# A change to a kernel

A Trainium2 kernel in raw Bass. Each change is traced through the code before it is run; then its result is given, and at the end why.

## The inputs

From the reference program:

~~~python
D_MODEL = 1024
BATCH = 1
SEQ = 512
DEPTH = 1
CHUNK = 128
RET_HEADS = 4
RET_DK = 128
RET_DV = 256
RET_QK_W = RET_HEADS * RET_DK
RET_V_W = RET_HEADS * RET_DV
SGU_GROUPS = 4
SGU_W = 1024
SGU_GW = SGU_W // SGU_GROUPS
D_FF = 2816
CONV_W = 3
ROPE_BASE = 10000.0
EPS = 1e-6
IN_SPLITS = (RET_QK_W, RET_QK_W, RET_V_W, RET_V_W, SGU_W, SGU_W, D_MODEL, D_MODEL)
IN_W = sum(IN_SPLITS)
HEAD_DIM = 64
A_HEADS = 8
A_KV_HEADS = 2
IDX_HEADS = 8
IDX_DIM = 64
TOPK_MAX = 256
B_HEADS = 8
B_KV_HEADS = 2
WINDOW = 128
Q_BLOCK = 128
D_FF_2 = 4 * D_MODEL
ROPE_THETA = 10000.0
RMS_EPS = 1e-6
LN_EPS = 1e-6
A_Q = A_HEADS * HEAD_DIM
A_KV = A_KV_HEADS * HEAD_DIM
IDX_Q = IDX_HEADS * IDX_DIM
B_Q = B_HEADS * HEAD_DIM
B_KV = B_KV_HEADS * HEAD_DIM
SPLIT_SIZES = (A_Q, A_KV, A_KV, IDX_Q, IDX_DIM, IDX_HEADS, B_Q, B_KV, B_KV, D_MODEL, D_MODEL)
D_IN = sum(SPLIT_SIZES)
_drawn_inputs = setup_inputs
def setup_inputs(seed=0):
    out = dict(first_inputs(seed))
    for name, value in second_inputs(seed + 1).items():
        if name != "x":
            out[name + "_2"] = value
    return out
def setup_inputs(seed=0):
    import zlib
    import numpy as np
    out = dict(_drawn_inputs(seed))
    spreads = {}
    factors = {'sgu_ln_b': 3.733,
     'b_spatial': 4.121,
     'conv_b': 3.042,
     'attn_norm_w_2': 8.0,
     'idx_k_norm_w_2': 8.0,
     'idx_k_norm_b_2': 8.0,
     'sinks_2': 41.012,
     'mlp_norm_w_2': 4.093,
     'final_norm_w_2': 8.05}
    for name, (base, spread) in spreads.items():
        noise = np.random.default_rng([zlib.crc32(name.encode()), seed]).standard_normal(out[name].shape)
        drawn = base * np.exp(spread * noise) if base else spread * noise
        out[name] = __import__('jax').numpy.asarray(drawn.astype(out[name].dtype))
    for name, factor in factors.items():
        out[name] = (out[name] * factor).astype(out[name].dtype)
    return out
~~~

## The kernel

This version passes the check below. Parts that the changes do not touch are left out, as marked.

~~~python
import concourse.bass as bass
from concourse import mybir
from contextlib import ExitStack
P = 128
D = 1024
S = 512
NT = S // P
KT = D // P
RET_H, RET_DK, RET_DV = 4, 128, 256
SGU_G = 4
FF = 2816
FB = FF // P
FF2 = 4096
HD = 64
HEADS, KV_HEADS = 8, 2
TOPK = min(256, S // 4)
EPS = 1e-6
NEG = -1.0e30
LOWEST = -3.0e38
STRIP = (2 * NT - 1) * P
IN1_G = 2 * RET_H * RET_DK + RET_H * RET_DV
IN1_U = IN1_G + RET_H * RET_DV
# ... lines 23 to 31 left out
IB_W = IN2_BQ - IN2_IQ2
PAIRS = 2 * NT * HEADS
TILE = [0, 1, 2, 3, 3, 2, 1, 0]
HEAD = [0, 4, 1, 5, 2, 6, 3, 7]
GA_IN = 7
GA_PARTS = 4 * (KT - GA_IN)
PARTS = [2 + 4 * n for n in range(GA_PARTS)] + [23 + n * 11 // 13 for n in range(13)] + [34, 34, 35]
A_T_AT = [2, 3, 4, 5, 6]
def part_of(n):
    if n < GA_PARTS:
        return 0, GA_IN + n // 4, n % 4, 4
    n -= GA_PARTS
    return 1, n // 2, n % 2, 2
def pair(kind, p):
    return [(kind, 2 * p), (kind, 2 * p + 1)] if 0 <= p < PAIRS // 2 else []
def attention_steps():
    steps = []
    for p in range(PAIRS // 2 + 4):
        step = []
# ... lines 51 to 57 left out
        if p > 4 * NT + 4 and p % 4 == 3:
            step.append(("o_split", p // 4 - 1))
        step += [("a_T", n) for n, at in enumerate(A_T_AT) if at == p]
        step += [("part", n) for n, at in enumerate(PARTS) if at == p]
        steps.append(step)
    return steps
def in_order(rank):
    return [e for step in ATTENTION for e in sorted(step, key=rank)]
def later(kind, ranks):
    steps = [[] for _ in range(len(ATTENTION) + 1)]
    for p, step in enumerate(ATTENTION):
        for e in sorted(step, key=lambda e: ranks[p % 2].get(e[0], 4)):
            steps[p + (e[0] == kind)].append(e)
    return [e for p, step in enumerate(steps)
            for e in sorted(step, key=lambda e: 3 if e[0] == kind else ranks[p % 2].get(e[0], 4))]
def has_ticket(kind, n):
    if kind == "part":
        return part_of(n)[2] == part_of(n)[3] - 1
    return kind not in ("values", "sums", "o_split")
ATTENTION = attention_steps()
EVENTS = [e for step in ATTENTION for e in step]
ACT_EVENTS = in_order(lambda e: {"logits": 0, "probs_T": 1, "out_T": 2, "o_split": 4}.get(e[0], 3))
DVE_EVENTS = later("out_T", {0: {"logits": 0, "probs_T": 1, "sums": 2}, 1: {"probs_T": 0, "sums": 1, "logits": 2}})
TICKETED = [e for e in EVENTS if has_ticket(*e)]
RETENTION = [("scores", 0), ("scores", 1), ("values", 0), ("scores", 2), ("values", 1),
             ("scores", 3), ("values", 2), ("values", 3)]
TICKETS = [("h1", 8), ("qkvg", 8), ("conv_cols", 1), ("spatial_T", 1), ("vg", 12), ("qk_T", 8), ("g_end", 4), ("ret", 24), ("sv", 8),
# ... lines 85 to 90 left out
UNITS = [("qkvg", 12), ("sv", 4), ("u", 4), ("a_ret", 4), ("y_ret", 4), ("a_sgu", 4), ("y_sgu", 4),
# ... lines 92 to 94 left out
def starts(parts):
    at, out = 0, {}
    for name, n in parts:
        out[name] = at
        at += n
    return out, at
T0, N_TICKETS = starts(TICKETS)
ROTATING, COLUMN_BANK, VALUES_BANK = 5, 5, 6
PROBS_B, PROBS_A = 8, 8
LATE_COLUMNS = ((1, KT - 2), (1, KT - 1))
def banks():
    out, rotating = [], 0
    for t in range(N_TICKETS):
        n = t - T0["attention"]
        if not 0 <= n < len(TICKETED):
            out.append(t % 8)
        elif TICKETED[n][0] == "part" and part_of(TICKETED[n][1])[:2] not in LATE_COLUMNS:
            out.append(COLUMN_BANK)
        else:
            out.append(rotating % ROTATING)
            rotating += 1
    return out
BANK = banks()
TURN = [BANK[:t].count(BANK[t]) for t in range(N_TICKETS)]
U0, N_UNITS = starts(UNITS)
UNIT = 2048
GIVEN = [0, *range(U0["out1"], N_UNITS)]
JOINT = {phase: U0[phase] + n - 2 for phase, n in (("out1", 4), ("down1", FB // 2), ("out2", 4))}
NEXT = {"out1": "up1", "down1": "kv_iq", "out2": "up2"}
def slot_tables():
    slot, free = {u: u % 2 for u in range(N_UNITS)}, {u: u for u in range(N_UNITS)}
    for phase, u in JOINT.items():
        slot[u], slot[u + 1] = (phase, 0), u % 2
        free[u], free[u + 1] = u - 1, u
        if phase in NEXT:
            slot[u + 2], slot[u + 3] = (u + 1) % 2, (phase, 1)
            free[u + 2], free[u + 3], free[u + 4] = u + 1, u + 1, u + 3
    return slot, free
SLOT, FREE = slot_tables()
def raw_count(u):
    return 32 * (u // 2 + u % 2)
def hi_count(u):
    return sum((v in GIVEN) == (u in GIVEN) for v in range(u + 1))
def event(kind, n):
    return T0["attention"] + TICKETED.index((kind, n))
def column_ticket(which, c):
    return event("part", next(n for n in range(len(PARTS)) if part_of(n)[:2] == (which, c) and has_ticket("part", n)))
B_KV = [T0["b_kv_0"], T0["b_kv_0"] + 1, T0["b_kv_1"], T0["b_kv_1"] + 1]
G_B = [T0["g_b_0"], T0["g_b_1"], T0["g_b_2"]] + [T0["g_b_3"] + n for n in range(5)]
G_A = [T0["g_a"] + c for c in range(GA_IN)] + [column_ticket(0, c) for c in range(GA_IN, KT)]
Y_B = [column_ticket(1, c) for c in range(KT)]
OTB_AT = 40
HI_AT = {1: U0["y_b"], GA_PARTS + 1: U0["y_b"] + 1, GA_PARTS + 9: U0["y_a"]}
def completion_order():
    order = list(range(N_TICKETS))
    for phase, h in (("out1", "h2"), ("down1", "h3"), ("out2", "h4")):
        o, h, k = T0[phase], T0[h], T0["kv_iq"]
        after = [o, o + 1, o + 2, o + 3, o + 4, h, h + 1, o + 5, o + 6, h + 2, h + 3, o + 7]
        if phase == "down1":
            after += [k, h + 4, h + 5, k + 1, h + 6, h + 7, k + 2, k + 3]
        for n, t in enumerate(after):
            order[t] = o + n
    return order
ORDER = completion_order()
FF2_Q = FF2 // 1024
PRODUCTS = ("A11 B11", "A12 B21", "S1 T1", "S2 T2", "S4 B22", "S3 T3", "A22 T4")
LOADS = ("B11", "B21", "B12", "B22")
CHAIN = {0: "a", 1: "b", 2: "c", 3: "a", 4: "c", 5: "a", 6: "a"}
OPENS = (0, 1, 2)
TO_X = ((0, 0), (0, 0), (2, 1), (0, 1), (0, 1), (2, 1), (2, 0))
VECTOR_LOW = 2
def second_mlp():
    up = [[("up", q, j) for j in range(4)] for q in range(FF2_Q)]
    down = [[("down", q, n) for n in range(7)] for q in range(FF2_Q)]
    out = up[0][2:] + up[1]
    for q in range(2, FF2_Q):
        out += down[q - 2] + up[q]
    return out + down[FF2_Q - 2] + down[FF2_Q - 1]
STREAM = second_mlp()
START = [STREAM.index(("down", q, 0)) for q in range(FF2_Q)]
RAW_SLOTS, W_SLOTS, A_SLOTS = 5, 3, 3
def low_count(v):
    by_vector = [kind == "down" and n == VECTOR_LOW for kind, _, n in STREAM]
    return by_vector[v], by_vector[:v + 1].count(by_vector[v])
def raw_places():
    free = [(None, s) for s in range(RAW_SLOTS)]
    place, turn, after, used = {}, {}, {}, [0] * RAW_SLOTS
    for v, (kind, q, j) in enumerate(STREAM):
        names = [j] if kind == "up" else LOADS if j == 0 else ()
        for name in names:
            freed, s = free.pop(0)
            used[s] += 1
            place[kind, q, name], turn[kind, q, name], after[kind, q, name] = s, used[s], freed
        if kind == "up":
            free.append((v, place[kind, q, j]))
        elif j >= 3:
            free.append((v, place[kind, q, {3: "B11", 4: "B22", 5: "B12", 6: "B21"}[j]]))
    return place, turn, after
PLACE, RAW_TURN, RAW_AFTER = raw_places()
HELD = {"B11": "B11", "B21": "B21", "B12": "B12", "B22": "B22", "T1": "B11", "T2": "B11", "T3": "B12", "T4": "B21"}
ADDS = ("T1", "T2", "T3", "T4")
TOKEN_SUMS = ("S3", "S1", "S2", "S4")
def tail_banks():
    out = []
    for kind, q, j in STREAM:
        for k in range(2):
            if kind == "up":
                out.append(2 + (2 * j + k) % 4)
            else:
                out.append({"a": 6 * (q % 2), "b": 2, "c": 4}[CHAIN[j]] + k)
    return out
TAIL_BANK = tail_banks()
class Count:
    def __init__(self, engine, sem):
        self.engine, self.sem, self.n = engine, sem, 0
    def up(self, instruction):
        instruction.then_inc(self.sem, 1)
        self.n += 1
    def wait(self):
        if self.n:
            self.engine.wait_ge(self.sem, self.n)
    def take(self, n=1):
        self.n += n
        self.engine.wait_ge(self.sem, self.n)
def two_blocks(nc: bass.Bass, a, out: bass.AP):
    f32 = mybir.dt.float32
    f32r = mybir.dt.float32r
    ALU = mybir.AluOpType
    ACT = mybir.ActivationFunctionType
    ctx = ExitStack()
    with ctx:
        BASE = (nc.sbuf_base + 31) // 32 * 32
        KB = 1024
        def at(name, shape, offset, dt=f32):
            return nc.alloc_sbuf_tensor_at(name, shape, dt, offset=int(BASE + offset))
# ... lines 230 to 245 left out
        A = small0 + 3776 + 832
# ... lines 247 to 336 left out
        tail_lo3 = at("tail_lo3", [P, UNIT], A + 32 * KB, f32r)
        a_hi = at("a_hi", [P, A_SLOTS, 4, S // 2], A + 64 * KB, f32r)
        a_lo = at("a_lo", [P, A_SLOTS, 4, S // 2], A + 76 * KB, f32r)
        s3 = at("s3", [P, 4, S // 2], 96 * KB)
        spare_at = {"out1": ((80, 88), (64, 72)), "down1": ((0, 8), (16, 24)), "out2": ((16, 24), (48, 56))}
        spare = {(phase, n): [at(f"{part}_{phase}_{n}", [P, UNIT], A + k * KB, f32r)
                              for part, k in zip(("spare_hi", "spare_lo"), pair)]
                 for phase, pairs in spare_at.items() for n, pair in enumerate(pairs)}
        def tail_raw_of(v):
            kind, q, j = STREAM[v]
            name = j if kind == "up" else HELD[PRODUCTS[j].split()[1]]
            return tail_raw[PLACE[kind, q, name]]
        def tail_slot(v):
            s = U0["up2"] % 2
            return [(w_hi[:, s, :], w_lo[:, s, :]), (tail_hi3[:, :], tail_lo3[:, :]),
                    (w_hi[:, 1 - s, :], w_lo[:, 1 - s, :])][v % W_SLOTS]
        def tokens_of(q, name):
            if name == "S3":
                return s3[:, :, :]
            k, t = {"A11": (0, 0), "S2": (0, 0), "A12": (1, 0), "S4": (1, 0), "A21": (0, 1), "S1": (0, 1),
                    "A22": (1, 1)}[name]
            return f2[q % 2][:, 4 * k:4 * k + 4, t * S // 2:(t + 1) * S // 2]
        def probs_of(s):
            return probs_b[:, s % PROBS_B, :] if s < NT * HEADS else probs_a[:, s % PROBS_A, :]
        def slot_of(u):
            s = SLOT[u]
            return (w_hi[:, s, :], w_lo[:, s, :]) if s in (0, 1) else [tile[:, :] for tile in spare[s]]
        ps = ctx.enter_context(nc.psum_tensor("ps", [P, 8, S], f32))
        def sem(name):
            return ctx.enter_context(nc.semaphore(name))
# ... lines 367 to 440 left out
        def bank(t):
            return ps[:, BANK[t], :]
        def await_psum(engine, t, i=0):
            engine.wait_ge(psum_ready, i * 8 + (ORDER[t] + 1))
        def await_evacuated(engine, t, i=0):
            engine.wait_ge(evacuated[BANK[t]], i + (TURN[t] + 1))
        def await_loaded(engine, kind, q, name):
            engine.wait_ge(tail_loaded[PLACE[kind, q, name]], 32 * RAW_TURN[kind, q, name])
        def await_low(engine, v):
            by_vector, n = low_count(v)
            engine.wait_ge(tail_low[by_vector], n)
        block = ctx.enter_context(nc.Block())
        @block.sync
        def _(sp):
            def load(u, src, k, i=0, per=0):
                if u >= 2 or per:
                    sp.wait_ge(unit_split, i * (2 * per) + 2 * (u - 1))
                if len(src.shape) == 4:
                    dst = raw[:, u % 2, :].rearrange("p (k h n) -> p k h n", k=k, h=2)
                    parts = [(dst[:, :, h, :], src[:, :, h, :]) for h in range(2)]
                else:
                    dst = raw[:, u % 2, 0:k * src.shape[2]].rearrange("p (k n) -> p k n", k=k)
                    parts = [(dst[:, h:h + k // 2, :], src[:, h:h + k // 2, :]) for h in (0, k // 2)]
                for h, (part, of) in enumerate(parts):
                    sp.dma_start(part, of).then_inc(raw_loaded[u % 2] if u or per else first_loaded[h], 16)
            def load_heads(u, src):
                sp.wait_ge(unit_split, 2 * (u - 1))
                dst = raw[:, u % 2, :].rearrange("p (k n) -> p k n", k=4)
                for g in range(KV_HEADS):
                    of = src[g * 4 * HD:(g + 1) * 4 * HD, :].rearrange("(k p) n -> p k n", p=HD)
                    sp.dma_start(dst[g * HD:(g + 1) * HD, :, :], of).then_inc(raw_loaded[u % 2], 16)
            def load_x(t):
                sp.dma_start(x[:, t, :], a["x"][0, t * P:(t + 1) * P, :]).then_inc(x_loaded[t], 16)
            load_x(0)
            load_x(1)
            def rows(name):
                return a[name].rearrange("(k p) n -> p k n", p=P)
            def wide(name, c, n=512):
                w = rows(name)
                return [w[:, h * 4:h * 4 + 4, c:c + n] for h in range(2)]
# ... lines 481 to 495 left out
            sp.dma_start(conv_rows[:, 3, :], a["conv_b"].rearrange("(j c) -> j c", c=P)).then_inc(tables_loaded, 16)
            for h, src in enumerate(wide("w_in", 512)):
                load(u + 2 + h, src, 4)
            with sp.Fori(1, 3) as i:
# ... lines 500 to 502 left out
            for b in range(2):
                for h, src in enumerate(wide("w_in", IN1_SV + b * 512)):
                    load(U0["sv"] + 2 * b + h, src, 4)
            def narrow(phase, name, c, n=4):
                for j in range(n):
                    load(U0[phase] + j, rows(name)[:, :, c + j * 256:c + j * 256 + 256], KT)
# ... lines 509 to 513 left out
            def long(phase, name, n, row0=0):
                w = rows(name)
                with sp.Fori(0, n // 2) as i:
                    for j in range(2):
                        load(U0[phase] + j, w[:, bass.ds(i * 4 + (row0 + 2 * j), 2), :], 2, i, 2)
                if n % 2:
                    load(U0[phase] + n - 1, w[:, row0 + 2 * n - 2:row0 + 2 * n, :], 2)
# ... lines 521 to 527 left out
            def load_wide2(phase, c, n=512):
                for h, src in enumerate(wide("w_in2", c, n)):
                    load(U0[phase] + h, src, 4)
            load_wide2("kv_iq", IN2_AK)
# ... lines 532 to 544 left out
            def load_tail(kind, q, name, src):
                freed, slot = RAW_AFTER[kind, q, name], PLACE[kind, q, name]
                if freed is None:
                    if slot < 2:
                        sp.wait_ge(unit_split, 2 * (U0["up2"] + slot + 1))
# ... lines 550 to 553 left out
                else:
                    await_low(sp, freed)
                    was, of, n = STREAM[freed]
                    if was == "down" and n in (3, 4):
                        sp.wait_ge(weights_added, 4 * of + (4 if n == 3 else 3))
                k = src.shape[1]
                dst = tail_raw[slot].rearrange("p (k n) -> p k n", k=k)
                for h in range(2):
                    half = slice(h * k // 2, (h + 1) * k // 2)
                    sp.dma_start(dst[:, half, :], src[:, half, :]).then_inc(tail_loaded[slot], 16)
            for kind, q, j in STREAM:
                if kind == "up":
                    c = q * 1024 + j * 256
# ... lines 567 to 578 left out
        def _(pool):
            def split(u, i=0, n=UNIT):
                s = u % 2
                hi, lo = slot_of(u)
                given = u in GIVEN
                if not given:
                    pool.wait_ge(raw_loaded[s], i * 32 + raw_count(u))
                    if u >= 2:
# ... lines 587 to 594 left out
            def split_all(u, end):
                if u % 2:
                    split(u)
                    u += 1
                with pool.Fori(0, (end - u) // 2) as i:
                    for s in range(2):
                        split(u + s, i)
                if (end - u) % 2:
                    split(end - 1)
# ... lines 604 to 618 left out
            for u in range(U0["out2"], U0["up2"]):
                split(u)
            for v in range(len(STREAM)):
                if low_count(v)[0]:
                    continue
                hi, lo = tail_slot(v)
# ... lines 625 to 630 left out
        def _(pe):
            h_in = Count(pe, h_made)
            def claim(t, i=0):
                if TURN[t]:
                    pe.wait_ge(evacuated[BANK[t]], i + TURN[t])
            def three(dst, a_hi, a_lo, b_hi, b_lo, start, stop, onto=False):
                first = nc.tensor.matmul(dst, a_hi, b_hi, start=start, stop=False, skip_group_check=onto)
                nc.tensor.matmul(dst, a_hi, b_lo, start=False, stop=False, skip_group_check=onto)
                return first, nc.tensor.matmul(dst, a_lo, b_hi, start=False, stop=stop, skip_group_check=onto)
            def weights(u, k, n, i=0, per=0, wait=True):
                if wait:
                    pe.wait_ge(unit_split, i * (2 * per) + 2 * (u + 1))
                pair = slot_of(u + per)
                return [w[:, 0:k * n].rearrange("p (k n) -> p k n", k=k) for w in pair]
# ... lines 645 to 663 left out
            def column(u, t, k, n, c, r_hi, r_lo, i=0, per=0, ready=None):
                hi, lo = weights(u, k, n, i, per, wait=c == 0)
                claim(t, i)
                for kk in range(k):
                    if ready:
                        ready(kk)
                    cc = slice(c * P, (c + 1) * P)
                    first, last = three(bank(t), hi[:, kk, cc], lo[:, kk, cc], r_hi[:, kk, :],
                                        r_lo[:, kk, :], kk == 0, kk == k - 1)
                    if c == 0 and kk == 0:
                        first.then_inc(unit_started, 1)
                last.then_inc(psum_ready, 1)
            def unit_T(u, t, k, n, r_hi, r_lo, i=0, per=0, ready=None):
                for c in range(n // P):
                    column(u, t + c, k, n, c, r_hi, r_lo, i, per, None if c else ready)
            def h1_transposes(tt, half):
                h_in.take()
                transposes(T0["h1"] + 4 * half + tt, [h_rows[:, 4 * half + n, tt * P:(tt + 1) * P] for n in range(4)])
# ... lines 682 to 756 left out
            def long(phase, n, l_hi, l_lo, ready, after=None):
                for j in range(n - 2):
                    unit_L(U0[phase] + j, T0[phase], 2 * j, l_hi, l_lo, j == 0, False, ready)
                if phase in JOINT:
                    last_two_L(U0[phase] + n - 2, T0[phase], 2 * n - 4, l_hi, l_lo, ready, after)
                else:
                    for j in range(n - 2, n):
                        unit_L(U0[phase] + j, T0[phase], 2 * j, l_hi, l_lo, False, j == n - 1, ready)
            def transposes(t, blocks, width=P):
                claim(t)
                for n, src in enumerate(blocks):
                    k = src.shape[0]
                    last = nc.tensor.transpose(ps[:, BANK[t], n * width:n * width + width], src, ident[0:k, 0:k])
                last.then_inc(psum_ready, 1)
            def h_transposes(phase, tt):
                h_in.take()
                for half in range(2):
                    transposes(T0[phase] + 2 * tt + half,
                               [h_rows[:, 4 * half + n, tt * P:(tt + 1) * P] for n in range(4)])
            def warm(t, n):
                for _ in range(n):
                    nc.tensor.matmul(bank(t), idle[:, 0:P], idle[:, P:P + S], start=True, stop=True)
            def await_h(phase, tt):
                for half in range(2):
                    await_evacuated(pe, T0[phase] + 2 * tt + half)
            def narrow(phase, r_hi, r_lo, ready=None):
                for j in range(4):
                    unit_T(U0[phase] + j, T0[phase] + 2 * j, KT, 256, r_hi, r_lo, ready=ready if j == 0 else None)
            def wide(phase, n=512):
                for h in range(2):
                    unit_N(U0[phase] + h, T0[phase], 4, n, 4 * h, h == 0, h == 1)
            def table_transposes():
                pe.wait_ge(tables_loaded, 16 * 9)
                transposes(T0["conv_cols"], [conv_rows[:, n, :] for n in range(4)], 2 * FB)
                transposes(T0["spatial_T"], [spatial[:, g, :] for g in range(SGU_G)])
# ... lines 792 to 872 left out
            def head_pairs(src, tt, t):
                transposes(t, [src[:, tt, r * P:(r + 1) * P] for r in range(4)])
            def await_tickets(base, n):
                for t in range(base, base + n):
                    await_evacuated(pe, t)
            def index_scores(tt):
                n = (tt + 1) * P
                for h in range(HEADS):
                    t = T0[f"index{tt}"] + h
                    claim(t)
                    r = slice(HD * (h % 2), HD * (h % 2) + HD)
                    nc.tensor.matmul(ps[:, BANK[t], 0:n], qT_a[r, h // 2, tt * P:(tt + 1) * P], kT_a[r, 0:n],
                                     start=True, stop=True).then_inc(psum_ready, 1)
            def gb_column(c):
                column(U0["g_b"] + c // 2, G_B[c], KT, 256, c % 2, hT_hi, hT_lo)
# ... lines 888 to 948 left out
            def swa_value(kb, g):
                return bkv[:, kb, P + g * HD:P + (g + 1) * HD]
            def dsa_value(kb, g):
                return kn[:, kb, P + g * HD:P + (g + 1) * HD]
# ... lines 953 to 1011 left out
            def claim_tail(e):
                b = TAIL_BANK[e]
                if b in TAIL_BANK[:e]:
                    pe.wait_ge(tail_taken, max(n for n in range(e) if TAIL_BANK[n] == b) + 1)
                else:
                    pe.wait_ge(evacuated[b], BANK.count(b))
                return ps[:, b, :]
            def up2_unit(v):
                hi, lo = [w.rearrange("p (k n) -> p k n", k=KT) for w in tail_slot(v)]
                await_low(pe, v)
                for c in range(2):
                    dst = claim_tail(2 * v + c)
                    cc = slice(c * P, (c + 1) * P)
                    for kk in range(KT):
                        first, last = three(dst, hi[:, kk, cc], lo[:, kk, cc], hT_hi[:, kk, :], hT_lo[:, kk, :],
                                            kk == 0, kk == KT - 1)
                        if c == 0 and kk == 0:
                            first.then_inc(tail_started, 1)
                    last.then_inc(tail_ready, 1)
            def down2_product(v, q, n):
                hi, lo = [w.rearrange("p (k n) -> p k n", k=4) for w in tail_slot(v)]
                s = (7 * q + n) % A_SLOTS
                await_low(pe, v)
                pe.wait_ge(a_lo_made, 7 * q + n + 1)
                for t in range(2):
                    dst = claim_tail(2 * v + t)
                    tok = slice(t * P, (t + 1) * P)
                    for kk in range(4):
                        first, last = three(dst, a_hi[:, s, kk, tok], a_lo[:, s, kk, tok], hi[:, kk, :], lo[:, kk, :],
                                            n in OPENS and kk == 0, kk == 3, n not in OPENS)
                        if t == 0 and kk == 0:
                            first.then_inc(tail_started, 1)
                    last.then_inc(tail_ready, 1)
            for at_v, (kind, q, j) in enumerate(STREAM):
                if kind == "up":
                    up2_unit(at_v)
                else:
                    down2_product(at_v, q, j)
        FIRST_ACT = [("square", 0), ("square", 1), ("high", 0), ("hT", 0, 0), ("high", 1), ("high", 2), ("square", 2),
                     ("hT", 1, 0), ("square", 3), ("hT", 2, 0), ("hT", 3, 0)] + [("hT", tt, 1) for tt in range(NT)]
        FIRST_DVE = [("rows", 0, 0), ("low", 0), ("hT", 0, 0), ("low", 1), ("rows", 1, 0), ("rows", 2, 0), ("hT", 1, 0),
                     ("rows", 3, 0), ("hT", 2, 0), ("rows", 0, 1), ("hT", 3, 0), ("rows", 1, 1), ("hT", 0, 1),
                     ("rows", 2, 1), ("hT", 1, 1), ("rows", 3, 1), ("hT", 2, 1), ("hT", 3, 1)]
        STEPS = [("A", 0), ("B", 0), ("A", 1), ("C", 0), ("B", 1), ("A", 2), ("C", 1), ("B", 2),
                 ("A", 3), ("C", 2), ("B", 3), ("C", 3)]
        @block.scalar
        def _(act):
# ... lines 1059 to 1063 left out
            def evacuate(t, dst, func, src=None):
                await_psum(act, t)
                nc.scalar.activation(dst, bank(t) if src is None else src, func).then_inc(evacuated[BANK[t]], 1)
            def give_hi(u, i=0, per=0, started=False, n=UNIT):
                s = u % 2
                act.wait_ge(raw_loaded[s], i * (16 * per) + raw_count(u))
                if started:
                    act.wait_ge(unit_started, FREE[u])
                nc.scalar.activation(slot_of(u)[0][:, 0:n], raw[:, s, 0:n], ACT.Copy).then_inc(hi_given, 1)
            def load_gain(n, src):
                act.dma_start(gain[:, n, :], src.partition_broadcast(P)).then_inc(gains_loaded, 16)
            def root_table():
                step.up(nc.scalar.activation(sq[:, 1:2], eps, ACT.Sqrt))
# ... lines 1077 to 1134 left out
            def decay_exp(h):
                act.wait_ge(decay_arg, h + 1)
                nc.scalar.activation(decay[:, h % 2, :], decay[:, h % 2, :], ACT.Exp).then_inc(decay_made, 1)
# ... lines 1138 to 1212 left out
            def up_unit(j, i=0):
                t = T0["up1"] + 2 * j
                if j >= 2 or not isinstance(i, int):
                    act.wait_ge(f_made, i * 4 + (j - 1))
                for c in range(2):
                    await_psum(act, t + c, i)
                    col = i * 4 + (j + c * FB)
                    nc.scalar.activation(taps[:, j % 2, c, :], bank(t + c), ACT.Identity,
                                         bias=conv[:, 3, bass.ds(col, 1)],
                                         scale=conv[:, 1, bass.ds(col, 1)]).then_inc(centre, 1)
                if j or not isinstance(i, int):
                    give_hi(U0["up1"] + j + 2, i, 4)
                await_evacuated(act, t, i)
# ... lines 1226 to 1241 left out
            boundary("norm", T0["down1"], T0["h3"])
            for n, name in enumerate(("ik_norm_w", "ik_norm_b")):
                act.dma_start(ik_gain[:, n, :], a[name].partition_broadcast(P)).then_inc(ik_gain_loaded, 16)
            def evacuate_pairs(t, dst):
                evacuate(t, dst.rearrange("p (r g d) -> p g r d", r=4, g=2), ACT.Copy,
                         bank(t).rearrange("p (g r d) -> p g r d", g=2, r=4))
            def evacuate_T(base, dst):
                for tt in range(NT):
                    evacuate(base + tt, dst[:, :, tt * P:(tt + 1) * P], ACT.Copy,
                             bank(base + tt).rearrange("p (r n) -> p r n", r=4))
            def index_positive(tt):
                n = (tt + 1) * P
                for h in range(HEADS):
                    s = (tt - 1) * HEADS + h
                    t = T0[f"index{tt}"] + h
                    await_psum(act, t)
                    if s >= HEADS:
                        act.wait_ge(hot, 2 * KT + s - HEADS + 1)
                    nc.scalar.activation(relu[:, h, 0:n], ps[:, BANK[t], 0:n],
                                         ACT.Relu).then_inc(evacuated[BANK[t]], 1)
            def evacuate_bkv(tt):
                evacuate(B_KV[tt], bkv[:, tt, :], ACT.Copy, ps[:, BANK[B_KV[tt]], 0:2 * P])
            def gate_b(c):
                evacuate(G_B[c], sig_b[:, c, :], ACT.Sigmoid)
# ... lines 1266 to 1373 left out
            root_table()
            for u in range(JOINT["out2"], U0["up2"] + 2):
                give_hi(u, started=True)
            boundary("plain", T0["out2"], T0["h4"])
            def tail_high(v):
                kind, q, j = STREAM[v]
                if kind == "up":
                    await_loaded(act, kind, q, j)
                else:
                    w = PRODUCTS[j].split()[1]
                    if w[0] == "B":
                        await_loaded(act, kind, q, w)
                    else:
                        act.wait_ge(weights_added, 4 * q + ADDS.index(w) + 1)
                if v < 2:
                    act.wait_ge(unit_started, U0["up2"] + 1)
                else:
                    act.wait_ge(tail_started, v - 1)
                nc.scalar.activation(tail_slot(v)[0], tail_raw_of(v), ACT.Copy).then_inc(tail_hi, 1)
            def token_high(v):
                kind, q, n = STREAM[v]
                a_n = 7 * q + n
                name = PRODUCTS[n].split()[0]
                if name[0] == "A":
                    act.wait_ge(squared, 8 * q + 8)
                else:
                    act.wait_ge(tokens_added, 4 * q + TOKEN_SUMS.index(name) + 1)
                if a_n >= A_SLOTS:
                    before = START[(a_n - A_SLOTS) // 7] + (a_n - A_SLOTS) % 7
                    act.wait_ge(tail_started, before + 2)
                else:
                    act.wait_ge(tail_started, 1)
                nc.scalar.activation(a_hi[:, a_n % A_SLOTS, :, :], tokens_of(q, name), ACT.Copy).then_inc(a_hi_made, 1)
            def square(v, c):
                kind, q, j = STREAM[v]
                if kind == "up":
                    chunk = f2[q % 2][:, 2 * j + c, :]
                    act.wait_ge(tail_taken, 2 * v + c + 1)
                    nc.scalar.activation(chunk, chunk, ACT.Square).then_inc(squared, 1)
            tail_high(0)
            tail_high(1)
            for c in range(4):
                await_evacuated(act, T0["up2"] + c)
                nc.scalar.activation(f2[0][:, c, :], f2[0][:, c, :], ACT.Square).then_inc(squared, 1)
            N = len(STREAM)
            for at_v in range(N):
                if at_v:
                    square(at_v - 1, 1)
                if at_v + 2 < N:
                    tail_high(at_v + 2)
                    if STREAM[at_v + 2][0] == "down":
                        token_high(at_v + 2)
                square(at_v, 0)
            root_table()
            for tt in range(2):
                rms_out.wait()
                act.wait_ge(tail_taken, 2 * (N - 3) + tt + 1)
                step.up(nc.scalar.activation(h_rows[:, :, tt * P:(tt + 1) * P],
                                             x[:, tt, :].rearrange("p (k n) -> p k n", k=KT), ACT.Square,
                                             accum_out=sq[:, 3:4]))
                step.wait()
                rms_out.up(nc.scalar.activation(rms[:, 2 * tt + 1:2 * tt + 2], sq[:, 3:4], ACT.Sqrt,
                                                bias=eps, scale=1.0 / D))
            for half in (1, 0):
                for tt in (2, 3):
                    act.wait_ge(tail_taken, 2 * (N - 1 - half) + tt - 1)
                    nc.scalar.activation(h_rows[:, 4 * half:4 * half + 4, tt * P:(tt + 1) * P],
                                         x[:, tt, half * S:half * S + S].rearrange("p (k n) -> p k n", k=4), ACT.Square,
                                         accum_out=tail_sq[:, 2 * half + tt - 2:2 * half + tt - 1]).then_inc(tail_squares, 1)
                    if half == 0:
                        act.wait_ge(tail_squares, tt + 1)
                        act.wait_ge(tail_bias, 1)
                        rms_out.up(nc.scalar.activation(rms[:, 2 * tt + 1:2 * tt + 2], tail_sq[:, tt - 2:tt - 1], ACT.Sqrt,
                                                        bias=tail_eps[:, tt - 2:tt - 1], scale=1.0 / D))
            act.wait_ge(out_made, NT + 1)
            act.dma_start(out[0, S - P:S, D // 2:D], out_rows[:, NT - 1, D // 2:D]).then_inc(stored, 16)
        @block.vector
        def _(dve):
            step = Count(dve, dve_step)
            rms_in = Count(dve, rms_made)
            h_out = Count(dve, h_made)
# ... lines 1455 to 1457 left out
            V = nc.vector
# ... lines 1459 to 1500 left out
            def low(u, n=UNIT):
                hi, lo = slot_of(u)
                dve.wait_ge(hi_given, hi_count(u))
                for c in (slice(0, n // 2), slice(n // 2, n)):
                    V.tensor_tensor(lo[:, c], raw[:, u % 2, c], hi[:, c].bitcast(f32),
                                    ALU.subtract).then_inc(unit_split, 1)
# ... lines 1507 to 1564 left out
            def rope(src, dst, heads, half, table, tt, tmp, tile_of, count):
# ... lines 1566 to 1574 left out
                last = V.tensor_tensor(tb, t4[:, :, ::-1, :], s, ALU.mult)
                if tile_of is None:
                    step.up(last)
                else:
# ... lines 1579 to 1587 left out
            def decay_args(h):
                if h:
                    dve.wait_ge(decay_arg, h)
                step.up(V.tensor_scalar(decay[:, h % 2, :], distance[:, :], 0.0, lg[:, h:h + 1], ALU.max, ALU.mult))
                step.up(V.tensor_scalar(decay[:, 2, :], distance[:, :], 0.0, gm[0][:, 4 + h:5 + h], ALU.min, ALU.mult))
                step.wait()
                V.tensor_tensor(decay[:, h % 2, :], decay[:, h % 2, :], decay[:, 2, :], ALU.add).then_inc(decay_arg, 1)
# ... lines 1595 to 1663 left out
            def y_low(c):
                hi_in.take()
                lo_out.up(V.tensor_tensor(yT_lo[:, c, :], uT[:, c, :], yT_hi[:, c, :].bitcast(f32), ALU.subtract))
# ... lines 1667 to 1680 left out
            def gate(t, gates, g_ticket, c):
                await_psum(dve, t)
                await_evacuated(dve, g_ticket)
                V.tensor_tensor(gates[:, c, :], bank(t), gates[:, c, :], ALU.mult).then_inc(evacuated[BANK[t]], 1)
            def gate_and_merge(base, gates, other, merged, g_tickets, hi, lo, other_tickets, late=None):
                def low(c):
                    hi_in.take()
                    lo_out.up(V.tensor_tensor(lo[:, c, :], merged[:, c, :], hi[:, c, :].bitcast(f32), ALU.subtract))
# ... lines 1689 to 1698 left out
            def columns(phase):
                return [T0[phase] + c for c in range(KT)]
# ... lines 1701 to 1769 left out
            def index_score(tt):
                n = (tt + 1) * P
                sc = score[tt]
                for h in range(HEADS):
                    await_evacuated(dve, T0[f"index{tt}"] + h)
                    w = ib[:, tt, 256 + HD + h:257 + HD + h]
                    if h == 0:
# ... lines 1777 to 1830 left out
            for kind, s in DVE_EVENTS:
                turn, h = s // HEADS, HEAD[s % HEADS]
                if kind == "logits":
# ... lines 1834 to 1843 left out
                    V.tensor_tensor_reduce(out=probs_of(s)[:, 0:nk * P], in0=ps[:, BANK[t], 0:nk * P], in1=added,
                                           scale=-(HD ** -0.5), scalar=least, op0=ALU.add, op1=ALU.min,
                                           accum_out=nm[:, turn % 2, h:h + 1]).then_inc(evacuated[BANK[t]], 1)
                    if s % HEADS == HEADS - 1 and not branch:
                        await_evacuated(dve, t)
                        V.tensor_tensor(sink_e[:, turn % 2, :], nm[:, turn % 2, :], sink, ALU.add).then_inc(sinks_arg, 1)
# ... lines 1850 to 1895 left out
            boundary("plain", T0["out2"], T0["h4"], None, 0)
            for c in range(4):
                t = T0["up2"] + c
                await_psum(dve, t)
                V.tensor_scalar(f2[0][:, c, :], bank(t), 0.0, None, ALU.max).then_inc(evacuated[BANK[t]], 1)
            def take(v, k):
                kind, q, j = STREAM[v]
                e = 2 * v + k
                if kind == "up":
                    c = 2 * j + k
                    if q >= 2 and c == 0:
                        dve.wait_ge(a_lo_made, 7 * (q - 1))
                    dve.wait_ge(tail_ready, e + 1)
                    V.tensor_scalar(f2[q % 2][:, c, :], ps[:, TAIL_BANK[e], :], 0.0, None,
                                    ALU.max).then_inc(tail_taken, 1)
                else:
                    first, half = TO_X[j]
                    row = x[:, first + k, half * S:half * S + S]
                    dve.wait_ge(tail_taken, e)
                    dve.wait_ge(tail_ready, e + 1)
                    V.tensor_tensor(row, ps[:, TAIL_BANK[e], :], row, ALU.add).then_inc(tail_taken, 1)
            def raw_part(q, name):
                return tail_raw[PLACE["down", q, HELD[name]]]
            def weight_sum(q, name):
                out = raw_part(q, name)
                if name == "T1":
                    await_loaded(dve, "down", q, "B11")
                    await_loaded(dve, "down", q, "B12")
                    await_low(dve, START[q])
                    made = V.tensor_tensor(out, raw_part(q, "B12"), out, ALU.subtract)
                elif name == "T2":
                    await_loaded(dve, "down", q, "B22")
                    await_low(dve, START[q] + 2)
                    made = V.tensor_tensor(out, raw_part(q, "B22"), out, ALU.subtract)
                elif name == "T3":
                    await_loaded(dve, "down", q, "B22")
                    dve.wait_ge(weights_added, 4 * q + 1)
                    made = V.tensor_tensor(out, raw_part(q, "B22"), out, ALU.subtract)
                else:
                    await_low(dve, START[q] + 1)
                    dve.wait_ge(weights_added, 4 * q + 2)
                    made = V.tensor_tensor(out, out, raw_part(q, "T2"), ALU.subtract)
                made.then_inc(weights_added, 1)
            def token_sum(q, name):
                out = tokens_of(q, name)
                if name == "S3":
                    dve.wait_ge(squared, 8 * q + 8)
                    if q:
                        dve.wait_ge(a_lo_made, 7 * (q - 1) + 6)
                    made = V.tensor_tensor(out, tokens_of(q, "A11"), tokens_of(q, "A21"), ALU.subtract)
                elif name == "S1":
                    dve.wait_ge(tokens_added, 4 * q + 1)
                    made = V.tensor_tensor(out, out, tokens_of(q, "A22"), ALU.add)
                elif name == "S2":
                    dve.wait_ge(tokens_added, 4 * q + 2)
                    dve.wait_ge(a_lo_made, 7 * q + 1)
                    made = V.tensor_tensor(out, tokens_of(q, "S1"), out, ALU.subtract)
                else:
                    dve.wait_ge(tokens_added, 4 * q + 3)
                    dve.wait_ge(a_lo_made, 7 * q + 2)
                    made = V.tensor_tensor(out, out, tokens_of(q, "S2"), ALU.subtract)
                made.then_inc(tokens_added, 1)
            def token_low(v):
                kind, q, n = STREAM[v]
                a_n = 7 * q + n
                dve.wait_ge(a_hi_made, a_n + 1)
                V.tensor_tensor(a_lo[:, a_n % A_SLOTS, :, :], tokens_of(q, PRODUCTS[n].split()[0]),
                                a_hi[:, a_n % A_SLOTS, :, :].bitcast(f32), ALU.subtract).then_inc(a_lo_made, 1)
            def weight_low(v):
                hi, lo = tail_slot(v)
                dve.wait_ge(tail_hi, v + 1)
                V.tensor_tensor(lo, tail_raw_of(v), hi.bitcast(f32), ALU.subtract).then_inc(tail_low[1], 1)
            N = len(STREAM)
            for at_v in range(N - 1):
                if at_v:
                    take(at_v - 1, 1)
                kind, q, n = STREAM[at_v]
                coming = next((c for c in range(FF2_Q) if START[c] - at_v in (1, 2)), None)
                if kind == "down" and n == 0:
                    token_sum(q, "S2")
                elif kind == "down" and n == 1:
                    token_sum(q, "S4")
                if kind == "down" and 1 <= n <= 3:
                    weight_sum(q, ADDS[n])
                if coming is not None:
                    token_sum(coming, TOKEN_SUMS[2 - (START[coming] - at_v)])
                if at_v + 2 < N and STREAM[at_v + 2][0] == "down":
                    token_low(at_v + 2)
                if coming is not None and START[coming] - at_v == 1:
                    weight_sum(coming, "T1")
                if kind == "down" and n == 0:
                    weight_low(at_v + 2)
                take(at_v, 0)
            def root(tt):
                rms_in.take()
                r = rstd[:, 2 * tt + 1:2 * tt + 2]
                step.up(V.reciprocal(r, rms[:, 2 * tt + 1:2 * tt + 2]))
                step.wait()
                return r
            def final_gain(tt, half):
                cc = slice(half * S, half * S + S)
                step.up(V.tensor_tensor(out_rows[:, tt, cc], x[:, tt, cc], gain[:, 1, cc], ALU.mult))
            take(N - 2, 1)
            for tt in range(2):
                V.scalar_tensor_tensor(out_rows[:, tt, :], x[:, tt, :], root(tt), gain[:, 1, :],
                                       ALU.mult, ALU.mult).then_inc(out_made, 1)
            dve.wait_ge(tail_taken, 2 * N - 2)
            for tt in (2, 3):
                final_gain(tt, 1)
            dve.wait_ge(tail_squares, 2)
            V.tensor_scalar(tail_eps, tail_sq[:, 2:4], 1.0 / D, EPS, ALU.mult, ALU.add).then_inc(tail_bias, 1)
            for k in range(2):
                take(N - 1, k)
                dve.wait_ge(tail_taken, 2 * N - 1 + k)
                final_gain(2 + k, 0)
            r = root(2)
            V.tensor_scalar(out_rows[:, 2, :], out_rows[:, 2, :], r, None, ALU.mult).then_inc(out_made, 1)
            r = root(3)
            for half in range(2):
                cc = slice(half * S, half * S + S)
                V.tensor_scalar(out_rows[:, 3, cc], out_rows[:, 3, cc], r, None, ALU.mult).then_inc(out_made, 1)
_INS = {"x": "x", "g_pre_mix": "g_pre_mix", "w_in": "w_in", "ret_decay_logit": "ret_decay_logit",
# ... lines 2018 to 2025 left out
_LAYERED = {"attn_norm", "w_in2", "ik_norm_w", "ik_norm_b", "w_branch_a", "w_branch_b", "w_out2",
            "mlp_norm", "w_up2", "w_down2"}
def _tables(np):
    def rope(half):
        inv = (1.0 / (10000.0 ** (np.arange(half, dtype=np.float64) / half))).astype(np.float32)
        ang = np.arange(S, dtype=np.float32)[:, None] * inv[None, :]
        c, s = np.cos(ang.astype(np.float64)), np.sin(ang.astype(np.float64))
        t = np.stack([c, -s, s], axis=1).astype(np.float32)
        return np.ascontiguousarray(t.reshape(NT, P, 3, half).transpose(1, 0, 2, 3))
    q, k = np.arange(P)[:, None], np.arange(P)[None, :]
    band = np.concatenate([np.where(k > q, 0.0, NEG), np.where(k <= q, 0.0, NEG)], axis=1)
    distance = np.arange(STRIP)[None, :] - (NT - 1) * P - np.arange(P)[:, None]
    return {"rope1": rope(RET_DK // 2), "rope2": rope(HD // 2), "band": band.astype(np.float32),
            "distance": distance.astype(np.float32), "ident": np.eye(P, dtype=np.float32)}
def kernel(**inputs):
# ... lines 2041 to 2046 left out
    def declare(name, array):
        arrays[f"in_{name}"] = array
        a[name] = nc.dram_tensor(f"in_{name}", array.shape, _mybir.dt.from_np(array.dtype),
                                 kind="ExternalInput").ap()
# ... lines 2051 to 2056 left out
    out = nc.dram_tensor("out", (1, S, D), _mybir.dt.float32, kind="ExternalOutput").ap()
# ... lines 2058 to 2061 left out
~~~

## The check

Each version is built for the chip and then run in the instruction-level simulator with its race detector on. The run must end, and the outputs must be finite and agree with the reference within bounds. A version can fail by a data race, a semaphore race, a deadlock, NaN or inf, wrong values, a read of memory that it has not written, or a refusal by the build. The simulator fills memory that was never written with NaN and refuses most reads of bytes that still belong to an earlier tile.

## Change 1, to the kernel above

~~~diff
--- before.py
+++ after.py
@@ -162,19 +162,21 @@
 CHAIN = {0: "a", 1: "b", 2: "c", 3: "a", 4: "c", 5: "a", 6: "a"}
 OPENS = (0, 1, 2)
 TO_X = ((0, 0), (0, 0), (2, 1), (0, 1), (0, 1), (2, 1), (2, 0))
-VECTOR_LOW = 2
+VECTOR_LOW = (2, 3, 5, 6)
+BETWEEN = (("up", 0), ("down", 0), ("down", 1), ("up", 1), ("down", 2), ("down", 3), ("up", 2), ("down", 4), ("up", 3),
+           ("down", 5), ("down", 6))
 def second_mlp():
     up = [[("up", q, j) for j in range(4)] for q in range(FF2_Q)]
     down = [[("down", q, n) for n in range(7)] for q in range(FF2_Q)]
-    out = up[0][2:] + up[1]
-    for q in range(2, FF2_Q):
-        out += down[q - 2] + up[q]
-    return out + down[FF2_Q - 2] + down[FF2_Q - 1]
+    out = up[0][2:] + up[1] + down[0]
+    for q in range(1, FF2_Q - 1):
+        out += [up[q + 1][n] if kind == "up" else down[q][n] for kind, n in BETWEEN]
+    return out + down[FF2_Q - 1]
 STREAM = second_mlp()
-START = [STREAM.index(("down", q, 0)) for q in range(FF2_Q)]
+AT = {step: v for v, step in enumerate(STREAM)}
 RAW_SLOTS, W_SLOTS, A_SLOTS = 5, 3, 3
 def low_count(v):
-    by_vector = [kind == "down" and n == VECTOR_LOW for kind, _, n in STREAM]
+    by_vector = [kind == "down" and n in VECTOR_LOW for kind, _, n in STREAM]
     return by_vector[v], by_vector[:v + 1].count(by_vector[v])
 def raw_places():
     free = [(None, s) for s in range(RAW_SLOTS)]
@@ -1399,7 +1401,7 @@
                 else:
                     act.wait_ge(tokens_added, 4 * q + TOKEN_SUMS.index(name) + 1)
                 if a_n >= A_SLOTS:
-                    before = START[(a_n - A_SLOTS) // 7] + (a_n - A_SLOTS) % 7
+                    before = AT["down", (a_n - A_SLOTS) // 7, (a_n - A_SLOTS) % 7]
                     act.wait_ge(tail_started, before + 2)
                 else:
                     act.wait_ge(tail_started, 1)
@@ -1420,9 +1422,9 @@
                 if at_v:
                     square(at_v - 1, 1)
                 if at_v + 2 < N:
-                    tail_high(at_v + 2)
                     if STREAM[at_v + 2][0] == "down":
                         token_high(at_v + 2)
+                    tail_high(at_v + 2)
                 square(at_v, 0)
             root_table()
             for tt in range(2):
@@ -1921,18 +1923,18 @@
                 if name == "T1":
                     await_loaded(dve, "down", q, "B11")
                     await_loaded(dve, "down", q, "B12")
-                    await_low(dve, START[q])
+                    await_low(dve, AT["down", q, 0])
                     made = V.tensor_tensor(out, raw_part(q, "B12"), out, ALU.subtract)
                 elif name == "T2":
                     await_loaded(dve, "down", q, "B22")
-                    await_low(dve, START[q] + 2)
+                    await_low(dve, AT["down", q, 2])
                     made = V.tensor_tensor(out, raw_part(q, "B22"), out, ALU.subtract)
                 elif name == "T3":
                     await_loaded(dve, "down", q, "B22")
                     dve.wait_ge(weights_added, 4 * q + 1)
                     made = V.tensor_tensor(out, raw_part(q, "B22"), out, ALU.subtract)
                 else:
-                    await_low(dve, START[q] + 1)
+                    await_low(dve, AT["down", q, 1])
                     dve.wait_ge(weights_added, 4 * q + 2)
                     made = V.tensor_tensor(out, out, raw_part(q, "T2"), ALU.subtract)
                 made.then_inc(weights_added, 1)
@@ -1970,21 +1972,20 @@
                 if at_v:
                     take(at_v - 1, 1)
                 kind, q, n = STREAM[at_v]
-                coming = next((c for c in range(FF2_Q) if START[c] - at_v in (1, 2)), None)
-                if kind == "down" and n == 0:
-                    token_sum(q, "S2")
-                elif kind == "down" and n == 1:
-                    token_sum(q, "S4")
-                if kind == "down" and 1 <= n <= 3:
-                    weight_sum(q, ADDS[n])
+                coming = next((c for c in range(FF2_Q) if AT["down", c, 0] - at_v in (1, 2)), None)
+                if kind == "down" and n < 2:
+                    token_sum(q, TOKEN_SUMS[2 + n])
                 if coming is not None:
-                    token_sum(coming, TOKEN_SUMS[2 - (START[coming] - at_v)])
+                    token_sum(coming, TOKEN_SUMS[2 - (AT["down", coming, 0] - at_v)])
+                nearest = STREAM[at_v + 1]
+                if nearest[0] == "down" and 2 <= nearest[2] <= 4:
+                    weight_sum(nearest[1], ADDS[nearest[2] - 1])
                 if at_v + 2 < N and STREAM[at_v + 2][0] == "down":
                     token_low(at_v + 2)
-                if coming is not None and START[coming] - at_v == 1:
+                    if low_count(at_v + 2)[0]:
+                        weight_low(at_v + 2)
+                if coming is not None and AT["down", coming, 0] - at_v == 1:
                     weight_sum(coming, "T1")
-                if kind == "down" and n == 0:
-                    weight_low(at_v + 2)
                 take(at_v, 0)
             def root(tt):
                 rms_in.take()
~~~

### Trace

1. The hunks.
- Hunk 1: `VECTOR_LOW` grows from product 2 to (2, 3, 5, 6); `STREAM` is reordered by `BETWEEN`; `START` becomes `AT`. Touches `PLACE`, `RAW_AFTER`, `TAIL_BANK`, `tail_low` counts, slots `v % 3`.
- Hunk 2: `token_high` finds `before` through `AT` (`tail_started`, `a_hi`).
- Hunk 3: ScalarE issues `token_high(at_v + 2)` before `tail_high(at_v + 2)`.
- Hunk 4: `weight_sum` looks up `await_low` through `AT`.
- Hunk 5: VectorE loop: T2 to T4 keyed on `nearest`, `weight_low` for four products per q.

2. New stream, notation U(q,j), D(q,n). v0-1 U(0,2..3); v2-5 U(1,0..3); v6-12 D(0,0..6); v13 U20, 14 D10, 15 D11, 16 U21, 17 D12, 18 D13, 19 U22, 20 D14, 21 U23, 22 D15, 23 D16; v24-34 the same with U3, D2; v35-41 D(3,0..6). N = 42, as before (14 + 28).

3. PSUM banks. Up: j=0 and j=2 give banks 2,3; j=1 and j=3 give 4,5. Chain a: 6·(q%2)+k, chain b: 2,3, chain c: 4,5. Chain b is product 1 alone. Chain c is products 2 (opens) and 4 (accumulates with `start=False`). Question: does an up step overwrite an open chain? For q=1: D11 (v15) on 2,3; U21 (v16) on 4,5 before D12 opens; D12 (v17) on 4,5; U22 (v19) on 2,3, after chain b has ended; D14 (v20) on 4,5; U23 (v21) on 4,5 after chain c has ended. Chain a (v14, 18, 22, 23) sits on 6,7, which no up step uses; q=2 uses 0,1. `claim_tail` waits `tail_taken` for the last user of the bank, and `take` increments in order of e. No chain is broken.

4. `f2` reuse. U20 writes `f2[0]` chunk 0 at `take(13, 0)` after `dve.wait_ge(a_lo_made, 7 * (q - 1))` = 7. `token_low` of D06 is issued at at_v=10, so the count is reachable; it follows `a_hi_made` 7 and all sums of q=0. Later chunks come behind it on VectorE, and the D1 products read `f2[1]`. U30 needs 14: D16's low is issued at at_v=21, before at_v=24. D2 needs `squared` 24: squares count 4 + 4 + 8 + 8 = 24 at U23 (v21), issued at ScalarE at_v=22; S3 of q=2 is at VectorE at_v=23. Closed by `squared`.

5. VectorE order for q=0. at_v=4: S3, low(D00). at_v=5: S1, low(D01), T1. at_v=6: S2, low(D02 tokens), `weight_low(8)`. at_v=7: S4, nearest D02 gives `ADDS[1]` = T2, token low D03, `weight_low(9)`. at_v=8: T3, token low D04. at_v=9: T4, token low D05, `weight_low(11)`. at_v=10: `weight_low(12)`. `weight_low(8)` waits `tail_hi` 9, which needs T1 (at_v=5); `weight_low(9)` needs T2, issued just before it; `weight_low(11)` needs T3, `weight_low(12)` T4. `weights_added` keeps order T1..T4. ScalarE at_v=6: `token_high(8)` needs S1, `tail_started` for a_n=2 is 1; `tail_high(8)` needs `tail_started` 7, so D00 started, which needs `tail_taken` only for bank 0,1 history. No cycle for q=0.

6. VectorE order for q=1. S3 at 12 (needs `a_lo_made` 6, D05 low at 9), token low D10 at 12; S1, low D11, T1 at 13; S2 at 14; at 15 S4, token low D12, `weight_low(17)`; at 16 nearest D12 gives T2, token low D13 (S2 made at 14), `weight_low(18)`; at 17 T3; at 18 token low D14 (S4 at 15); at 19 T4; at 20 `weight_low(22)`; at 21 `weight_low(23)`. T3 at 17 also overwrites B12, read by T1 earlier under `weights_added`. Every sum precedes its consumer. ScalarE's `token_high(17)` at at_v=15: a_n=9, before = D06 (v12), waits `tail_started` 14; D06's `a_hi` reads completed once v13's first matmul completed, since the Trainium skill (PSUM — Partial Sum Buffer) states matmuls complete in program order. `token_high(20)`: a_n=11, before = D11 (v15), waits 17. `a_lo` is written after `a_hi_made`. Closed.

7. Raw slots. Free [0..4]. v0-5 take 0,1,2,3,4,0; free becomes [1(v1),2(v2),3(v3),4(v4),0(v5)]. v6 pops B11=1, B21=2, B12=3, B22=4. v9 frees 1, v10 4, v11 3, v12 2: free [0(v5),1(9),4(10),3(11),2(12)]. U20 takes 0. D10: B11=1, B21=4, B12=3, B22=2(v12). U21, U22 reuse slot 0 after v13, v16; free at v19: [0(16),1(18)], U22 pops 0; v20 appends B22; U23 pops 1(v18). Slot freed by D13 waits `weights_added` 4·1+4 = 8, T4 at VectorE at_v=19. Question: does the load of U23 cycle? T4 at 19 needs `take(18,1)`, D13 on PE, not v21. ScalarE's `tail_high(21)` at at_v=19 precedes `square(19,0)`; VectorE at 19 and 20 needs no new square. `weight_low(22)` at 20 needs `tail_high(22)`, after `square(19,*)`, which need `take(19,0)` and `take(19,1)`, both earlier on VectorE. The load of U22 needs low(16) only. No cycle.

8. Loads for q=1 against T1. B22 waits low(12), VectorE at 10. B12 waits low(11). Freed at v11 (n=5): T3 read B22 and wrote B12, earlier than hi and low of v11. Freed at n=6: T4 in B21, its reader is low(12), now on VectorE and counted by `low_count`. Freed at n=4 waits `weights_added` 3 for T3's read; T2's read precedes it via the in-order count. `await_low` of B22 on GpSimd covers the split. T2 overwrites T1 after `await_low(dve, AT["down", q, 2])`; T4 reads T2 after `weights_added` 4q+2 and overwrites B21 after low(D,q,1).

9. `w_lo` reuse by `weight_low(v)`: waits `tail_hi` v+1, and `tail_high(v)` waited `tail_started` v−1, so v−2 has started and v−3 completed. The previous low on that slot (read of hi) precedes PE's v−3 via `await_low`. Operands match the old `weight_low`. The GpSimd body is left out; it skips by `low_count(v)[0]`. GpSimd in order: v20's low needs `tail_hi` 21 only.

10. q=2 handover. After v23 free: v21 pops 1, leaving [0(19),2(20)], then 1(21), 3(22), 4(23). U30 takes 0(19); D20 takes 2(20), 1(21), 3(22), 4(23). B22 waits low(23), VectorE at 21; T1 at 24. Reachable. D30 (v35): S3 at VectorE at_v=33 needs `squared` 32, `square(32,1)` at ScalarE at_v=33, needing `take(32,1)`, issued just ahead at VectorE 33. `square(32,0)` at ScalarE 32 follows `token_high(34)` (A22) and `tail_high(34)` (T4 at 30). `token_high(35)` follows `square(32,1)`. Likewise D00 with U13 at v5: S3 at VectorE 4 needs `squared` 8, from v1; D10 needs 16, from v5.

11. Row adds into `x`: `dve.wait_ge(tail_taken, e)` serialises them. The last three steps remain D34..D36 in the same positions, so the closing code holds. At_v=39 issues `weight_low(41)` with T4 at 38. `tail_low[1]` and `tail_hi` have single producers; counts remain exact.

12. Weighing. No broken chain, cycle or unordered access was found. The riskiest new access is the load of U23 into slot 1 while T4 reads T2 there, closed by `sp.wait_ge(weights_added, 4 * of + (4 if n == 3 else 3))`. The forecast is a pass.

Verdict before the run: it passes the check (chance of passing: 80 in 100).

### Result

The version passed the check. It also gave the right result on a Trainium2 chip.

## Why change 1 passed

A near version deadlocked:

~~~text
DeadlockException: Deadlock detected!
simulate(): machine quiescent with 19 timeline(s) still parked — deadlock:
  core 0 I-12032: parked on SemWait { wait: SyncWait { sync_type: semaphore, id: 188, ant_name: Some("a_hi_made"), wait_mode: sem_ge_imm, wait_value: Some(4), wait_reg: None }, receive_overhead_ns: 7 }
  core 0 I-569: parked on SemWait { wait: SyncWait { sync_type: semaphore, id: 181, ant_name: Some("tail_low_dve"), wait_mode: sem_ge_imm, wait_value: Some(2), wait_reg: None }, receive_overhead_ns: 0 }
[cut]
~~~

From that version to this one:

~~~diff
--- before.py
+++ after.py
@@ -1423,7 +1423,7 @@
                     square(at_v - 1, 1)
                 if at_v + 2 < N:
-                    tail_high(at_v + 2)
                     if STREAM[at_v + 2][0] == "down":
                         token_high(at_v + 2)
+                    tail_high(at_v + 2)
                 square(at_v, 0)
             root_table()
@@ -1978,4 +1978,7 @@
                 if coming is not None:
                     token_sum(coming, TOKEN_SUMS[2 - (AT["down", coming, 0] - at_v)])
+                nearest = STREAM[at_v + 1]
+                if nearest[0] == "down" and 2 <= nearest[2] <= 4:
+                    weight_sum(nearest[1], ADDS[nearest[2] - 1])
                 if at_v + 2 < N and STREAM[at_v + 2][0] == "down":
                     token_low(at_v + 2)
@@ -1984,6 +1987,4 @@
                 if coming is not None and AT["down", coming, 0] - at_v == 1:
                     weight_sum(coming, "T1")
-                if kind == "down" and 1 <= n <= 3:
-                    weight_sum(q, ADDS[n])
                 take(at_v, 0)
             def root(tt):
~~~

The tightest place is D(0,3), step v=9, now split by VectorE because `VECTOR_LOW = (2, 3, 5, 6)`. The rule comes from the code: a wait must be met by an increment that is not queued behind it. The Trainium skill (PSUM — Partial Sum Buffer) states that the ScalarE and VectorE queues are strict FIFO.

`tail_high(9)` waits `weights_added` 2, which T2 gives. In the near version ScalarE at at_v=7 issued `tail_high(at_v + 2)` before `token_high`, while VectorE issued `token_low(9)` ahead of `weight_sum(q, ADDS[n])`. `token_low(9)` has a_n=3 and waits `a_hi_made` 4, the wait of I-12032. ScalarE sat on T2, and T2 sat behind that wait. `weight_low(9)` is VectorE's second low, so `tail_low_dve` 2 never came; I-569 is likely the load into the slot freed at v=9.

Here `weight_sum(nearest[1], ADDS[nearest[2] - 1])` issues T2 at at_v=7 before `token_low(9)` and `weight_low(9)`. T2 needs the B22 load and `weight_low(8)`, issued at at_v=6. The ScalarE swap alone would not suffice (not run): `weight_low(9)` would wait `tail_hi` 10 with T2 still behind it. Before the change T2 at n=1 also preceded `token_low`.

The trace in hindsight. The forecast was right. Step 5 decided it by placing T2 ahead of `token_low(9)` and `weight_low(9)`; step 6 did the same for q=1. Step 12 named the slot-1 load as riskiest; the near run points to this T2 ordering instead.

Step 5 is false in "needs `tail_taken` only for bank 0,1 history": D00 is the first tail user of banks 0,1, so `claim_tail` waits `evacuated[b]` for `BANK.count(b)`, and D00 also waits `await_low(pe, v)` and `a_lo_made` 1.

Step 9's "v20's low needs `tail_hi` 21 only" rested on the left-out GpSimd body. The run ending settles that this body closes no cycle.

To carry over. When work such as `weight_low` moves onto an engine that also produces its input (`weight_sum`), list that engine's issue order trip by trip and check that each increment comes before every wait that depends on it, including through another engine's queue.
